# A change to a kernel

A Trainium2 kernel in raw Bass. Each change is traced through the code before it is run; then its result is given, and at the end why.

## The inputs

From the reference program:

~~~python
D_MODEL = 1024
BATCH = 1
SEQ = 256
DEPTH = 1
DA_HEADS = 8
DA_HEAD_DIM = 64
DA_V_DIM = 2 * DA_HEAD_DIM
DA_QK_W = DA_HEADS * 2 * DA_HEAD_DIM
DA_V_W = DA_HEADS * DA_V_DIM
Q_BLOCK = 128
DIL_PAIRS = ((128, 1), (512, 4), (2048, 16))
DIL_HEADS_PER_GROUP = 4
DIL_HEADS = DIL_HEADS_PER_GROUP * len(DIL_PAIRS)
DIL_HEAD_DIM = 64
DIL_W = DIL_HEADS * DIL_HEAD_DIM
DIL_OUT_W = DIL_HEADS_PER_GROUP * DIL_HEAD_DIM
N_BRANCH = 2
IN_COLS = 2 * DA_QK_W + DA_V_W + 3 * DIL_W + N_BRANCH * D_MODEL
ROPE_THETA = 500000.0
ROT_DIM = 16
D_FF = 2816
EPS = 1e-6
NEG = -1e30
N_META = 16
D_HY = 512
HY_GROUPS = 8
HY_SHORT = 3
HY_EMB = 33
HY_BANDS = (HY_EMB - 1) // 2
HY_FFN = 64
HY_TARGET = 1e-2
HY_DECAY_HI = 0.3
HY_DECAY_LO = 1.5
D_RG = 1024
RG_HEADS = 8
RG_HEAD_DIM = D_RG // RG_HEADS
RG_CONV = 4
RG_C = 8.0
PEER_HEADS = 8
N_KEYS = 128
N_EXPERTS = N_KEYS * N_KEYS
D_KEY = 256
D_HALF = D_KEY // 2
PEER_TOPK = 16
PEER_CHUNK = 16
D_IN = 3 * D_HY + 2 * D_RG + 2 * D_MODEL
def setup_inputs(seed=0):
    out = dict(first_inputs(seed))
    for name, value in second_inputs(seed + 1).items():
        if name != "x":
            out[name + "_2"] = value
    return out
def setup_inputs(seed=0):
    import zlib
    import numpy as np
    out = dict(_drawn_inputs(seed))
    spreads = {}
    factors = {'g_final_2': 8.287,
     'g_mix_2': 2.815,
     'b_gate_2': 7.675,
     'hy_conv_b_2': 2.895,
     'hy_b1_2': 2.889,
     'hy_freq_2': 8.0,
     'rg_gate_b_2': 27.47,
     'g_ffn_2': 30.728,
     'rg_conv_b_2': 6.03}
    for name, (base, spread) in spreads.items():
        noise = np.random.default_rng([zlib.crc32(name.encode()), seed]).standard_normal(out[name].shape)
        drawn = base * np.exp(spread * noise) if base else spread * noise
        out[name] = __import__('jax').numpy.asarray(drawn.astype(out[name].dtype))
    for name, factor in factors.items():
        out[name] = (out[name] * factor).astype(out[name].dtype)
    return out
~~~

## The kernel

This version passes the check below. Parts that the changes do not touch are left out, as marked.

~~~python
import math
from contextlib import ExitStack
import numpy as np
import concourse.bass as bass
from concourse import mybir
F32 = mybir.dt.float32
F32R = mybir.dt.float32r
I32 = mybir.dt.int32
U32 = mybir.dt.uint32
BF16 = mybir.dt.bfloat16
ALU = mybir.AluOpType
ACT = mybir.ActivationFunctionType
AX = mybir.AxisListType
P = 128
D = 1024
KT = D // P
T = 256
NM = 16
L = T + NM
FF = 2816
FT = FF // P
EPS = 1e-6
DA_H = 8
DH = 64
DIL = ((1, 64), (4, 64), (16, 64))
DIL_H = 4
# ... lines 27 to 31 left out
HYT = HY // P
# ... lines 33 to 36 left out
PH = 8
NK = 128
NA = 96
N_EARLY = 48
TOPK = 16
# ... lines 42 to 44 left out
NW = 3
CW = 1024
SIX = ("ffn1", "qk", "va", "vd", "ffn2", "rgx", "hyena", "wq")
FIVE = ("rgg", "gl", "rgout", "out2")
STAGES = [
    ("ffn1", 3 * FT), ("qk", 28), ("va", KT), ("vd", KT), ("gates", 16), ("proj_b", 2), ("proj_a", 8),
    ("out1", 8), ("ffn2", 3 * FT), ("rgx", 8), ("hyena", 12), ("rggate", 4), ("rgg", 8), ("gl", 16),
    ("hyout", 4), ("rgout", 8), ("out2", 8), ("wq", 16), ("experts", 2 * NK),
# ... lines 53 to 57 left out
def _split_plan():
    by, hi, lo, before, slot = [], [], [], [], []
    turn, kind = 0, None
    made = {"hi": 0, "pool": 0, "dve": 0}
    for name, n in STAGES:
        for r in range(n):
            c = START[name] + r
            who = "pool"
            if name in ("proj_b", "rggate", "hyout"):
                who = None
            elif name in FIVE:
# ... lines 69 to 75 stand in the diff
            if who:
                made["hi"] += 1
                made[who] += 1
            was, kind = kind, SIX if name in SIX else FIVE if name in FIVE else kind if not who else None
            turn = 3 if kind != was else turn
            slot.append(turn % (2 * NW) if kind == SIX else (0, 1, 2, 6, 7)[turn % 5] if kind == FIVE else r % NW if name == "experts" else c % NW)
            turn += who is not None
            by.append(who)
            hi.append(made["hi"])
            lo.append(made[who] if who else None)
            same = [b for b in range(c) if by[b] and slot[b] == slot[c] and (b >= START["experts"]) == (name == "experts")]
            before.append(same[-1] if same else None)
    return by, hi, lo, before, slot
# ... lines 89 to 97 left out
COL, N_COLS = {}, 0
# ... lines 99 to 110 left out
def build(nc, x_d, meta_d, pos_d, stream_d, cols_d, w1_d, w2_d, w3_d, zt_d, decay_d, dft_d, idft_d, mask_d, sq_d, keys_d, out_d):
    with ExitStack() as ctx:
# ... lines 113 to 116 left out
        def over(name, under, at, shape):
            return nc.alloc_sbuf_tensor_at(name, shape, dtype=F32R, offset=place[under] + 4 * at)
        def sem(name):
            return ctx.enter_context(nc.semaphore(name))
        ring = sb("ring", [P, NS, CW])
# ... lines 122 to 126 left out
        ident, swap, ones = square[:, 0, :], square[:, 1, :], square[:, 2, :]
# ... lines 128 to 133 left out
        aux = sb("aux", [P, 6240])
        HI_AT, MORE_AT = NK * T - NW * CW, 14592
        main_hi = over("main_hi", "arena", HI_AT, [P, NW, CW])
        more_hi = over("more_hi", "arena", MORE_AT, [P, NW, CW])
        low_hi = over("low_hi", "arena", 0, [P, 2, CW])
        ring_lo = over("ring_lo", "ring", 0, [P, NS, CW])
        h_parts = over("h_hi", "sq", 0, [P, KT, L]), over("h_lo", "h", 0, [P, KT, L])
        VALUES_AT, MAPS_AT = 9472, 19712
        oa_parts = over("oa_parts", "arena", VALUES_AT, [P, 2, DA_H, T])
        ffn_part = over("ffn_part", "arena", VALUES_AT + 2 * DA_H * T, [P, 2, 2, T])
# ... lines 144 to 150 stand in the diff
                self.base, self.at = base, at
            def take(self, *shape):
                n = int(np.prod(shape))
                piece = self.base[:, self.at:self.at + n]
                self.at += n
                assert self.at <= self.base.shape[1], (self.at, self.base.shape)
                if len(shape) == 2:
                    piece = piece.rearrange("p (a b) -> p a b", a=shape[0])
                if len(shape) == 3:
                    piece = piece.rearrange("p (a b c) -> p a b c", a=shape[0], b=shape[1])
                return piece
        def col(name, n=0):
            at = COL[name] + n
            return cols[:, at:at + 1]
        def split_pair(s, *shape):
            return s.take(*shape), s.take(*shape)
        s = Space(aux)
# ... lines 168 to 170 left out
        QUADS = T // 4
        def pair_of(piece):
            return piece.rearrange("p (t e) -> p t e", t=8)
        s = Space(aux, NW * CW)
        sels = [[s.take(4, NK) for _ in range(2)] for _ in range(2)]
        first_row, first_place, second_key = s.take(T), s.take(T), s.take(T)
        iota = s.take(NK)
        place_hot, row_weight = [pair_of(s.take(128)), pair_of(swap)], [pair_of(s.take(64)), pair_of(small[:, 0:64])]
        io16 = s.take(TOPK)
# ... lines 180 to 190 stand in the diff
        decay = s.take(3, 2, HY)
        kfb, ksum, kdif = s.take(2, HY), s.take(3, HY), s.take(3, HY)
        assert s.at <= HI_AT
        s = Space(arena)
        rope_c, rope_s = s.take(T), s.take(T)
# ... lines 196 to 198 left out
        first = s.at
# ... lines 200 to 207 left out
        dl_p.append(Space(da_p.rearrange("p a b c -> p (a b c)")).take(3, 2, T))
        assert s.at <= HI_AT
# ... lines 210 to 214 left out
        s = Space(arena, first + 4 * T)
# ... lines 216 to 218 left out
        s = Space(arena)
# ... lines 220 to 228 left out
        assert s.at <= HI_AT
        s = Space(arena, 24384 + 4 * T)
# ... lines 231 to 233 left out
        s = Space(arena)
# ... lines 235 to 237 left out
        s = Space(arena, TOP_AT)
        assert N_EARLY <= 88 and N_EARLY % 6 == 0 and NA % 6 == 0 and (NK - 2 - NA) % 6 == 0
# ... lines 240 to 243 left out
        ew = s.take(3, 2, PH * TOPK)
        assert s.at <= HI_AT
        s = Space(arena, TOP_AT)
        cand = s.take(2, PH, PAIRS)
        s = Space(arena, TOP_AT)
# ... lines 249 to 254 left out
        assert s.at <= TOP_AT + 42 * NK
        gates_all = arena[:, :].rearrange("p (e t) -> p e t", t=T)
        landed = [sem(f"landed{i}") for i in range(NS)]
        chunk_done = sem("chunk_done")
# ... lines 259 to 280 left out
        act_gated, act_hi = sem("act_gated"), sem("act_hi")
# ... lines 282 to 294 left out
        rg_gated, rg_tanh, rg_den, rg_sqrt, rg_ready, decay_ready = (
            sem("rg_gated"), sem("rg_tanh"), sem("rg_den"), sem("rg_sqrt"), sem("rg_ready"), sem("decay_ready"))
        merged2_ready = sem("merged2_ready")
        lam_e, sp_ready = sem("lam_e"), sem("sp_ready")
        pq_copied, sc_out, sc_copied = sem("pq_copied"), sem("sc_out"), sem("sc_copied")
        cv_ready, ce_ready, ew_ready, ew_turned, ewt_ready = (
            sem("cv_ready"), sem("ce_ready"), sem("ew_ready"), sem("ew_turned"), sem("ewt_ready"))
        sel_ready, g_token, g_copied, g_gated, late_gated = sem("sel_ready"), sem("g_token"), sem("g_copied"), sem("g_gated"), sem("late_gated")
        gelu_ready, peer_act = sem("gelu_ready"), sem("peer_act")
        stored = sem("stored")
        N_CONST = 8
        def acc(n):
            return ps[:, n // 2, (n % 2) * T:(n % 2 + 1) * T]
        def token_tiles(w):
            return ((P, slice(0, 2)), (NM, slice(2, 3)))[:1 if w == T else 2]
        def rstd(w):
            return ps[:, 7, 0:w]
        def gate_bank(n):
            return ps[:, 4 + n % 2 if n < DA_H else 7 if n == 14 else 6, 0:T]
        def real(buf, k):
            return buf[:, k, NM:L]
        def ffn_up(base, j):
            return base + (1 if j == 0 else 3 * j)
        def ffn_down(base, j):
            return base + (3 * FT - 1 if j == FT - 1 else 3 * j + 4)
        def hi_part(c):
            if c >= START["experts"]:
                return peer_hi[:, SLOT[c], :]
            if SLOT[c] >= 2 * NW:
                return low_hi[:, SLOT[c] - 2 * NW, :]
            return main_hi[:, SLOT[c], :] if SLOT[c] < NW else more_hi[:, SLOT[c] - NW, :]
# ... lines 326 to 337 left out
        def later(n, i, step):
            return i * step + n if step else n
        def expert_u(e):
            return e if e < NA else 2 * NA + (0 if e == NA else 2 * (e - NA) - 1)
        def expert_v(e):
            return NA + e if e < NA else 2 * NK - 1 if e == NK - 1 else 2 * NA + 2 * (e - NA) + 2
        N_PAIRS = (NK - 2 - NA) // 6
        LEAD, AFTER = 3, 2
        def up_to(q):
            if q < 0:
                return N_EARLY
            return N_EARLY + LEAD + (NA - N_EARLY - LEAD - AFTER) * q // (QUADS - 1) if q < QUADS else NA
        def late_before(e):
# ... lines 351 to 356 stand in the diff
        @block.sync
        def _(sp):
            for n in range(KT // 2):
                sp.dma_start(x[:, 2 * n:2 * n + 2, NM:L], x_d[:, 2 * n:2 * n + 2, :]).then_inc(loaded_part[n], 16)
            for c in range(NS):
                sp.dma_start(ring[:, c, :], stream_d[c]).then_inc(landed[c], 16)
            whole = (N_CHUNKS - NS) // NS
            with sp.Fori(0, whole) as i:
                for m in range(NS):
                    sp.wait_ge(chunk_done, i * NS + (m + 1))
                    sp.dma_start(ring[:, m, :], stream_d[bass.ds(i * NS + (NS + m), 1), :, :].rearrange("a p n -> p (a n)")).then_inc(landed[m], 16)
# ... lines 368 to 375 left out
        def _(pool):
            def lo(c, i=0, his=0, los=0):
                if LO[c] > 1:
                    pool.wait_ge(lo_pool, later(LO[c] - 1, i, los))
                pool.wait_ge(hi_ready, later(HI[c], i, his))
                nc.gpsimd.tensor_tensor(ring_lo[:, c % NS, :], ring[:, c % NS, :], hi_part(c).bitcast(F32), ALU.subtract).then_inc(lo_pool, 1)
            def run(c, n):
                with pool.Fori(0, n // NS) as i:
                    for m in range(NS):
                        lo(c + m, i, NS, NS)
                for m in range(n - n % NS, n):
                    lo(c + m)
            def ffn(base, first):
                for r in range(first, 4):
                    lo(base + r)
                with pool.Fori(0, (FT - 2) // 2) as i:
# ... lines 392 to 394 left out
                lo(base + 3 * FT - 1)
# ... lines 396 to 402 left out
            run(START["qk"], START["gates"] - START["qk"])
            run(START["gates"], START["proj_b"] - START["gates"])
            run(START["proj_a"], START["ffn2"] - START["proj_a"])
            ffn(START["ffn2"], 0)
            run(START["rgx"], START["rggate"] - START["rgx"])
            run(START["wq"], START["experts"] - START["wq"])
            pool.wait_ge(lo_pool, LO[START["experts"] - 1])
            pool.wait_ge(x_ready, 8 * 4)
            nc.gpsimd.iota(iota, pattern=[[1, NK]], base=0, channel_multiplier=0, allow_small_or_imprecise_dtypes=True).then_inc(iota_ready, 1)
            pool.wait_ge(iota_ready, 2)
            nc.gpsimd.iota(io16, pattern=[[1, TOPK]], base=0, channel_multiplier=0, allow_small_or_imprecise_dtypes=True).then_inc(iota_ready, 1)
# ... lines 414 to 420 stand in the diff
                for m in range(2, 8):
                    lo(base + expert_u(NA + m), i, 12, 6)
        @block.scalar
        def _(act_e):
# ... lines 425 to 442 left out
            def gained(n, name, half):
                for k in range(KT):
                    if k == 2:
                        root(n, T, half)
                    A(h[:, k, 0:T], acc(k), ACT.Copy, scale=col(name, k)).then_inc(gy_ready, 1)
            def scaled_hi(n, k, name):
                A(h_parts[0][:, k, NM:L], real(x, k), ACT.Copy, scale=col(name, k)).then_inc(h_hi, 1)
                squared_in(n, k, real(x, k))
            def down_squares(n, f, base):
                for b in range(KT // 2):
                    if b < KT // 2 - 1:
                        act_e.wait_ge(y_done, 3 * f + b + 1)
                    else:
                        hi_to(base + 3 * FT + 3)
                        act_e.wait_ge(chunk_done, base + 3 * FT)
                    squared_in(n, 2 * b, acc(2 * b))
                    squared_in(n, 2 * b + 1, acc(2 * b + 1))
            def hi(c, i=0, step=0):
                act_e.wait_ge(landed[c % NS], later(16 * (c // NS + 1), i, step // NS * 16))
                if BEFORE[c] is not None:
                    act_e.wait_ge(chunk_done, later(BEFORE[c] + 1, i, step))
                A(hi_part(c), ring[:, c % NS, :], ACT.Copy).then_inc(hi_ready, 1)
            todo = [0]
            def hi_to(c):
                for n in range(todo[0], c + 1):
                    if BY[n]:
                        hi(n)
                todo[0] = c + 1
            def input_hi(ready, w=T):
                for k in range(KT):
                    act_e.wait_ge(h_ready, ready + k + 1)
                    A(h_parts[0][:, k, L - w:L], h[:, k, L - w:L], ACT.Copy).then_inc(h_hi, 1)
# ... lines 475 to 477 left out
            for k in range(KT):
                if k % 2 == 0:
                    act_e.wait_ge(loaded_part[k // 2], 16)
                A(h_parts[0][:, k, NM:L], real(x, k), ACT.Copy, scale=col("g_pre_ffn1", k)).then_inc(h_hi, 1)
# ... lines 482 to 495 left out
            def ffn(f, base):
                def one(n, buf):
                    act_e.wait_ge(scaled, n)
                    A(silu[:, buf, :], ps[:, 4 + buf, 0:T], ACT.Silu).then_inc(silu_ready, 1)
                def turn(m, i=0, step=0):
                    for r in range(3 * m + 2, 3 * m + 5):
                        hi(base + r, i, 3 * step)
                    act_e.wait_ge(act_ready, i * 2 + (f * FT + m - 1) if step else f * FT + m - 1)
                    one(i * 2 + (f * FT + m + 1) if step else f * FT + m + 1, m % 2)
                if f:
                    hi_to(base + 4)
                one(f * FT + 1, 0)
                hi_to(base + 7)
                one(f * FT + 2, 1)
# ... lines 510 to 520 left out
                with act_e.Fori(0, (FT - plain) // 2) as i:
                    for m in (plain, plain + 1):
                        turn(m, i, 2)
                todo[0] = base + 3 * FT + 2
# ... lines 525 to 543 left out
            for n in range(28):
# ... lines 545 to 547 left out
                A(raw[:, n % 2, :], qk_bank(n)[:, 0:T], ACT.Copy).then_inc(raw_copied, 1)
# ... lines 549 to 553 left out
            for b in range(4):
                A(va[:, b // 2, (b % 2) * 512:(b % 2 + 1) * 512], ps[:, b, :], ACT.Copy, scale=rstd_t[:, b // 2:b // 2 + 1]).then_inc(v_copied, 1)
# ... lines 556 to 566 left out
            for hd in range(DA_H):
# ... lines 568 to 573 left out
                A(da_at[:, hd % 2, :], ps[:, 6, :], ACT.Copy).then_inc(da_tcopied, 1)
# ... lines 575 to 582 left out
            for j in range(DIL_H):
# ... lines 584 to 590 left out
                A(dl_pt[:, :, :, :].rearrange("p a b c -> p a (b c)"), ps[:, 3:6, :], ACT.Copy).then_inc(dl_tcopied, 1)
# ... lines 592 to 601 left out
            for hd in range(DA_H):
                act_e.wait_ge(oa_ready, hd + 1)
                A(oa_parts[:, 0, hd, :], oa[:, hd, :], ACT.Copy).then_inc(oa_hi, 1)
            act_e.wait_ge(gate_copied, 2 * KT)
            A(sg[:, 13:16, :], sg[:, 13:16, :], ACT.Sigmoid).then_inc(sg_ready, 1)
            for n in range(KT):
                hi_to(START["proj_a"] + n + 3)
                act_e.wait_ge(merged_ready, n + 1)
                A(merged_parts[:, 0, n, :], mix_bank(n), ACT.Copy).then_inc(merged_hi, 1)
            for b in range(KT // 2):
# ... lines 612 to 616 left out
                squared_in(3, 2 * b, acc(2 * b))
                squared_in(3, 2 * b + 1, acc(2 * b + 1))
# ... lines 619 to 642 left out
            for n in range(12):
                part = (2, 1, 0)[n // 4] * HYT + n % 4
                act_e.wait_ge(chunk_done, START["hyena"] + n + 1)
                A(hu[:, n, :], in2_bank(RT + n)[:, 0:L], ACT.Identity, scale=col("hy_conv_w_2", 12 + part), bias=col("hy_conv_b_2", part)).then_inc(hy_tap, 1)
                hi_to(min(START["hyena"] + n + 5, START["rggate"] - 1))
            for d in range(2):
                for g in range(2):
# ... lines 650 to 657 left out
                    if d == 0 and g == 0:
                        for n in range(3):
                            act_e.wait_ge(vt_turned, n + 1)
                            A(vt(n)[0:LT[n][1], :], ps[0:LT[n][1], n, :], ACT.Copy).then_inc(vt_ready, 1)
                    hi_to(START["rgg"] + 1 + 2 * d + g)
            def rgg_copy(n):
                act_e.wait_ge(chunk_done, START["rgg"] + n + 1)
                A(gg[:, n, :], side_bank(n)[:, 0:T], ACT.Copy).then_inc(rgg_copied, 1)
# ... lines 666 to 687 left out
            A(gg[:, :, :], gg[:, :, :], ACT.Gelu_apprx_tanh).then_inc(gg_gelu, 1)
            for n in range(16):
# ... lines 690 to 695 left out
                elif n == 12:
                    act_e.wait_ge(rg_ready, 1)
                    A(gg_parts[:, 0, :, :], gg[:, :, :], ACT.Copy).then_inc(gg_hi, 1)
            hi_to(START["rgout"] + 3)
            for n in range(KT):
                hi_to(START["rgout"] + n + 3)
                act_e.wait_ge(merged2_ready, n + 1)
                A(merged2_parts[:, 0, n, :], side_bank(n)[:, 0:T], ACT.Copy).then_inc(merged2_hi, 1)
# ... lines 704 to 714 left out
            def scores_out(g):
                for t in range(2):
                    act_e.wait_ge(sc_out, 2 * g + t + 1)
                    A(sc[:, t, 4 * g:4 * g + 4, :].rearrange("p a b -> p (a b)"), ps[:, 2 * t + g % 2, :], ACT.Copy).then_inc(sc_copied, 1)
            for n in range(16):
                act_e.wait_ge(chunk_done, START["wq"] + n + 1)
                A(pq[:, n, :], wq_bank(n)[:, 0:T], ACT.Copy).then_inc(pq_copied, 1)
                if n and n % 4 == 0:
                    scores_out(n // 4 - 1)
                hi_to(START["wq"] + min(n + 5, 16 + NW - 1))
            scores_out(3)
            base = START["experts"]
            def ahead(e, dst, i=0, step=0):
                n = base + e + 1
                act_e.wait_ge(chunk_done, i * step + n if step else n)
                A(dst, ps[:, 4 + e % 2, 0:T], ACT.Gelu_apprx_tanh).then_inc(gelu_ready, 1)
                hi(base + e + NW, i, step)
            with act_e.Fori(0, N_EARLY // 6 - 1) as i:
                for m in range(6):
                    ahead(m, gates_all[:, bass.ds(i * 6 + m, 1), :].rearrange("p a t -> p (a t)"), i, 6)
            act_e.wait_ge(cv_ready, 2)
            A(ew[:, 2, :, :], ew[:, 2, :, :], ACT.Exp).then_inc(ce_ready, 1)
            for e in range(N_EARLY - 6, N_EARLY):
                ahead(e, gates_all[:, e, :])
            def beside(e):
                at = 4 * joins(e)
                act_e.wait_ge(chunk_done, base + e + 1)
# ... lines 742 to 750 stand in the diff
                act_e.wait_ge(g_token, q + 1)
                e = up_to(q)
                A(gates_all[:, e:NK, 4 * q:4 * q + 4], quad_bank(q).rearrange("p (t e) -> p e t", t=4)[:, e:NK, :], ACT.Copy).then_inc(g_copied, 1)
            for q in range(QUADS):
                for e in range(up_to(q - 1), up_to(q)):
                    beside(e)
                gates_out(q)
            for e in range(up_to(QUADS - 1), NA):
                beside(e)
            with act_e.Fori(0, NA // 6) as i:
                for m in range(6):
                    hi(base + NA + NW + m, i, 6)
            def expert(done, buf):
                act_e.wait_ge(chunk_done, done)
                A(ge_p[:, buf, :], ps[:, 4 + buf, 0:T], ACT.Gelu_apprx_tanh).then_inc(gelu_ready, 1)
            act_e.wait_ge(peer_act, NA)
            expert(base + expert_u(NA) + 1, 0)
            hi(base + 2 * NA + 3)
            expert(base + expert_u(NA + 1) + 1, 1)
            with act_e.Fori(0, N_PAIRS) as i:
                for m in range(2, 8):
                    hi(base + 2 * NA + 2 * m, i, 12)
                    hi(base + 2 * NA + 2 * m + 1, i, 12)
                    act_e.wait_ge(peer_act, i * 6 + (NA + m - 1))
                    expert(i * 12 + (base + expert_u(NA + m) + 1), m % 2)
# ... lines 776 to 781 left out
        def _(dve):
# ... lines 783 to 812 left out
            def scaled_lo(use, k, name):
                dve.wait_ge(h_hi, use * KT + k + 1)
                V.scalar_tensor_tensor(h_parts[1][:, k, NM:L], real(x, k), col(name, k), h_parts[0][:, k, NM:L].bitcast(F32), ALU.mult, ALU.subtract).then_inc(h_lo, 1)
# ... lines 816 to 822 left out
            def input_lo(use, w=T):
                for k in range(KT):
                    dve.wait_ge(h_hi, use * KT + k + 1)
                    V.tensor_tensor(h_parts[1][:, k, L - w:L], h[:, k, L - w:L], h_parts[0][:, k, L - w:L].bitcast(F32), ALU.subtract).then_inc(h_lo, 1)
            def lo(c, i=0, his=0, los=0):
                dve.wait_ge(hi_ready, later(HI[c], i, his))
                V.tensor_tensor(ring_lo[:, c % NS, :], ring[:, c % NS, :], hi_part(c).bitcast(F32), ALU.subtract).then_inc(lo_dve, 1)
            def low_part(parts, whole, n):
                return V.tensor_tensor(parts[:, 1, n, :], whole[:, n, :], parts[:, 0, n, :].bitcast(F32), ALU.subtract)
# ... lines 832 to 850 left out
            def filter_angle(layer):
                dve.wait_ge(flt_pe, layer + 1)
                b, at = COL[("hy_b1_2", "hy_b2_2")[layer]], COL["hy_freq_2"] + layer
                link(V.tensor_scalar(arg[0:FW, :], ps[0:FW, 7, 0:L], cols[0:FW, b:b + 1], cols[0:FW, at:at + 1], ALU.add, ALU.mult))
                reduce_angle(arg[0:FW, :], turn[0:FW, :]).then_inc(flt_arg, 1)
            def ffn(f, base):
                def one(n, done, buf):
                    dve.wait_ge(chunk_done, done)
                    both = ps[:, 4 + buf, :].rearrange("p (a t) -> p a t", a=2)
                    up = ps[:, 4 + buf, T:2 * T]
                    V.tensor_tensor(both, both, rstd_out[:].unsqueeze(1).to_broadcast([P, 2, T]), ALU.mult).then_inc(scaled, 1)
                    dve.wait_ge(silu_ready, n)
                    V.tensor_tensor(up, silu[:, buf, :], up, ALU.mult).then_inc(act_gated, 1)
                    dve.wait_ge(act_gated, n)
                    V.tensor_copy(ffn_act[0][:, buf, :], up).then_inc(act_hi, 1)
                    dve.wait_ge(act_hi, n)
                    V.tensor_tensor(ffn_act[1][:, buf, :], up, ffn_act[0][:, buf, :].bitcast(F32), ALU.subtract).then_inc(act_ready, 1)
                def turn_of(m, i=0, step=0):
                    lo(base + 3 * m + 1, i, 3 * step, step)
                    one(i * 2 + (f * FT + m + 1) if step else f * FT + m + 1, i * 6 + (base + 3 * m + 1) if step else base + 3 * m + 1, m % 2)
                one(f * FT + 1, base + 2, 0)
                lo(base + 4)
                one(f * FT + 2, base + 4, 1)
# ... lines 874 to 881 left out
                with dve.Fori(0, (FT - plain) // 2) as i:
# ... lines 883 to 892 left out
            def between(n):
                if n in (7, 10, 13):
# ... lines 895 to 902 left out
                    V.tensor_tensor(kdif[0:tn, m, :], kfb[0:tn, 0, :], back, ALU.subtract).then_inc(flt_k, 1)
# ... lines 904 to 910 left out
                if n == 25:
                    dve.wait_ge(lam_exp, 2)
                    link(V.tensor_tensor(small[:, 6:7], small[:, 5:6], small[:, 4:5], ALU.subtract))
# ... lines 914 to 1011 left out
            for hd in range(DA_H):
                dve.wait_ge(sub_spread, hd // 2 + 1)
                V.scalar_tensor_tensor(oa[:, hd, :], ot[:, hd, :], col("g_subln"), acc(hd), ALU.mult, ALU.mult).then_inc(oa_ready, 1)
# ... lines 1015 to 1021 left out
            def merged_low(n):
                dve.wait_ge(merged_hi, n + 1)
                V.tensor_tensor(merged_parts[:, 1, n, :], mix_bank(n), merged_parts[:, 0, n, :].bitcast(F32), ALU.subtract).then_inc(merged_lo, 1)
            for n in range(KT):
                link(V.tensor_tensor(merged[:, n, :], acc(n), sg[:, 8 + n, :], ALU.mult))
# ... lines 1027 to 1057 left out
            for n in range(12):
                dve.wait_ge(hy_tap, n + 1)
                src = in2_bank(RT + n)
                part = (2, 1, 0)[n // 4] * HYT + n % 4
                link(V.scalar_tensor_tensor(hu[:, n, 1:L], src[:, 0:L - 1], col("hy_conv_w_2", part), hu[:, n, 1:L], ALU.mult, ALU.add))
                V.scalar_tensor_tensor(hu[:, n, 0:L - 1], src[:, 1:L], col("hy_conv_w_2", 24 + part), hu[:, n, 0:L - 1], ALU.mult, ALU.add).then_inc(hy_conv, 1)
# ... lines 1064 to 1086 left out
            def spectrum(n):
# ... lines 1088 to 1094 left out
                V.tensor_tensor(ys[0:fn, n, 0, :], ys[0:fn, n, 0, :], ure, ALU.subtract).then_inc(ys_ready, 1)
# ... lines 1096 to 1144 left out
            V.tensor_tensor(gg_parts[:, 1, :, :], gg[:, :, :], gg_parts[:, 0, :, :].bitcast(F32), ALU.subtract).then_inc(gg_lo, 1)
# ... lines 1146 to 1148 left out
            for n in range(KT):
                link(V.tensor_tensor(sgl[:, n, :], acc(n), sgl[:, n, :], ALU.mult))
            def merged2_low(n):
                dve.wait_ge(merged2_hi, n + 1)
                V.tensor_tensor(merged2_parts[:, 1, n, :], side_bank(n)[:, 0:T], merged2_parts[:, 0, n, :].bitcast(F32), ALU.subtract).then_inc(merged2_lo, 1)
# ... lines 1154 to 1183 left out
            for t in range(2):
                link(V.tensor_copy(tif[:, t, :, :], tiu[:, t, :, :]))
                pair = tv[:, t, :, :].rearrange("p (h c) k -> p h c k", c=2)
                for i0, i1, js, at in ROWS:
                    ins = V.tensor_tensor(cand[:, t, :, at:at + (i1 - i0) * js].rearrange("p h (i j) -> p h i j", j=js),
# ... lines 1189 to 1193 left out
                V.tensor_tensor(ew[:, 2, t, :].rearrange("p (h k) -> p h k", k=TOPK), cv[:, t, :, :],
                                cv[:, t, :, 0:1].to_broadcast([P, PH, TOPK]), ALU.subtract).then_inc(cv_ready, 1)
# ... lines 1196 to 1210 left out
            link(V.tensor_tensor(place, cijf[:, 2, :, :], off, ALU.subtract))
            link(V.tensor_copy(spot_b[:, 0, :, :].rearrange("p t (k h) -> p t k h", h=PH), row.rearrange("p t (h k) -> p t k h", k=TOPK)))
            link(V.tensor_copy(spot_b[:, 1, :, :].rearrange("p t (k h) -> p t k h", h=PH), place.rearrange("p t (h k) -> p t k h", k=TOPK)))
            for t in range(2):
                keyf = tif[:, t, :, :].rearrange("p (h c) k -> p c k h", c=2)
                link(V.tensor_copy(key_b[:, t, :].rearrange("p (c k h) -> p c k h", c=2, k=TOPK), keyf))
                for c in range(2):
# ... lines 1218 to 1223 left out
                    link(V.tensor_tensor(ew[:, c, t, :].rearrange("p (h k) -> p k h", k=TOPK), hot[:, 0, :, :], hot[:, 1, :, :], ALU.add))
            dve.wait_ge(ce_ready, 1)
            wts = ew[:, 2, :, :].rearrange("p t (h k) -> p (t h) k", k=TOPK)
            link(V.tensor_reduce(small[:, 208:224], wts, AX.X, ALU.add))
            link(V.reciprocal(small[:, 208:224], small[:, 208:224]))
            V.tensor_tensor(wts, wts, small[:, 208:224].unsqueeze(2).to_broadcast([P, 2 * PH, TOPK]), ALU.mult).then_inc(ew_ready, 1)
            base = START["experts"]
            dve.wait_ge(ew_turned, 3)
# ... lines 1232 to 1249 left out
                hot = place_hot[q // 2 % 2][:, t, :].unsqueeze(2).to_broadcast([P, 4, 8, 16])
                row = row_weight[q // 2 % 2][:, t, :].unsqueeze(3).to_broadcast([P, 4, 8, 16])
                V.tensor_tensor(firsts.rearrange("p t (a b) -> p t a b", b=16), row, hot, ALU.mult).then_inc(sel_ready, 1)
            def late(e):
                at = 4 * joins(e)
# ... lines 1255 to 1261 stand in the diff
                t = slice(4 * q, 4 * q + 4)
                e = up_to(q)
                V.tensor_tensor(gates_all[:, 0:e, t], quad_bank(q).rearrange("p (t e) -> p e t", t=4)[:, 0:e, :], gates_all[:, 0:e, t], ALU.mult).then_inc(g_gated, 1)
            def finish(q):
                for e in range(up_to(q - 1), up_to(q)):
                    late(e)
                if q < QUADS:
                    gate_first(q)
            for q in range(QUADS):
                for e in range(up_to(q - 1), up_to(q)):
                    lo(base + e)
                if q % 2 == 0:
                    tables(q // 2)
                select(q)
                if q >= 2:
# ... lines 1277 to 1288 stand in the diff
                n = 2 * FT + e + 1
                V.tensor_copy(peer_part[0][:, buf, :], tile).then_inc(act_hi, 1)
# ... lines 1291 to 1324 stand in the diff
                    dve.wait_ge(y_done, 6 + n // 2 + 1)
                elif n % 2 == 0:
                    dve.wait_ge(chunk_done, N_CHUNKS)
                V.tensor_tensor(real(x, n), real(x, n), acc(n), ALU.add).then_inc(x_ready, 1)
            dve.wait_ge(x_ready, 40)
            norm_in(8, NORMS[8], lambda k: real(x, k), lambda k: real(h, k), T)
        @block.tensor
        def _(pe):
# ... lines 1333 to 1340 left out
            def low(c, i=0, step=0):
                pe.wait_ge(lo_pool if BY[c] == "pool" else lo_dve, later(LO[c], i, step))
            def product(out, c, cols_at, parts, start, stop):
                w_hi, w_lo = hi_part(c)[:, cols_at:cols_at + P], ring_lo[:, c % NS, cols_at:cols_at + P]
                M(out, w_hi, parts[0], start=start, stop=False, skip_group_check=True)
                M(out, w_hi, parts[1], start=False, stop=False, skip_group_check=True)
                return M(out, w_lo, parts[0], start=False, stop=stop, skip_group_check=True)
            def tile(c, out, parts, ready=None):
                low(c)
                for k in range(KT):
                    if ready:
                        pe.wait_ge(ready[0], ready[1] + k + 1)
                    ins = product(out, c, k * P, parts(k), k == 0, k == KT - 1)
# ... lines 1354 to 1358 left out
            def spread(out, column, tn):
                return M(out, column.to_broadcast([tn, P]), ident[0:tn, 0:tn], start=True, stop=True)
# ... lines 1361 to 1399 left out
            def ffn(f, base):
                def half(j, buf, part, i=0, step=0):
                    c = ffn_up(base, j) - 1 + part
                    low(c, i, step)
                    for k in range(KT):
                        if j == 0 and part == 0:
                            pe.wait_ge(h_lo, k + 1)
                        ins = product(ps[:, 4 + buf, part * T:(part + 1) * T], c, k * P, h_real(k), k == 0, k == KT - 1)
                    ins.then_inc(chunk_done, 1)
                def first(j, buf, i=0, step=0):
                    half(j, buf, 0, i, step)
                    half(j, buf, 1, i, step)
                def second(j, buf, begin, end, i=0, step=0):
                    c = ffn_down(base, j)
                    low(c, i, step)
                    for t in range(KT):
                        ins = product(acc(t), c, t * P, (ffn_act[0][:, buf, :], ffn_act[1][:, buf, :]), begin and t % 2 == 0, end)
                        if end and t % 2 and t < KT - 1:
                            ins.then_inc(y_done, 1)
                        if end and t == 6:
# ... lines 1420 to 1422 left out
                    if end:
                        for k in range(2, KT):
                            sum_of(4 * f + 1, k)
                def turn(m, i=0, step=0):
                    pe.wait_ge(act_ready, i * 2 + (f * FT + m - 1) if step else f * FT + m - 1)
                    first(m, m % 2, i, 2 * step)
                    pe.wait_ge(act_ready, i * 2 + (f * FT + m) if step else f * FT + m)
                    second(m - 1, (m - 1) % 2, False, False, i, step)
# ... lines 1431 to 1441 left out
                pe.wait_ge(act_ready, f * FT + 1)
# ... lines 1443 to 1455 left out
                with pe.Fori(0, (FT - plain) // 2) as i:
                    for m in (plain, plain + 1):
                        turn(m, i, 2)
                pe.wait_ge(act_ready, f * FT + FT)
                second(FT - 1, (FT - 1) % 2, False, True)
# ... lines 1461 to 1496 left out
            for n in range(4, 28):
                if n == 5:
                    pe.wait_ge(lam_exp, 1)
                elif n > 5:
# ... lines 1501 to 1543 left out
            for hd in range(DA_H):
# ... lines 1545 to 1550 left out
                for kt in range(2):
                    for q in range(2):
                        ins = nc.tensor.transpose(ps[:, 6, kt * T + q * P:kt * T + (q + 1) * P], da_a[:, hd % 2, q, kt * P:(kt + 1) * P], ident)
# ... lines 1554 to 1567 left out
            for j in range(DIL_H):
# ... lines 1569 to 1573 left out
                for g in range(3):
                    for kt in range(2):
                        for q in range(2):
                            ins = nc.tensor.transpose(ps[:, 3 + g, kt * T + q * P:kt * T + (q + 1) * P], dl_p[j % 2][:, g, q, kt * P:(kt + 1) * P], ident)
# ... lines 1578 to 1585 left out
                for n in range(6):
                    g, kt = n // 2, n % 2
                    at = (DIL_H * g + j) * DH
                    ins = M(ps[r0:r0 + DH, 7, 0:T], vd[:, kt, at:at + DH], dl_pt[:, g, kt, :], start=(n == 0), stop=(n == 5))
# ... lines 1590 to 1598 left out
            for hd in range(DA_H):
                for t in range(2):
                    c = 2 * hd + t
                    ins = spread(acc(hd)[:, t * P:(t + 1) * P], sub_rstd_t[:, c:c + 1], P)
# ... lines 1603 to 1609 left out
            for n in range(KT):
                c = START["proj_b"] + n // 4
                ins = tile_whole(c, acc(n), lambda k: odt[:, k, :], 2, (n % 4) * 2 * P)
                if n % 4 == 3:
                    ins.then_inc(chunk_done, 1)
            for n in range(KT):
                if n >= 4:
                    pe.wait_ge(merged_lo, n - 3)
                elif n == 2:
# ... lines 1619 to 1623 left out
            opening(START["out1"], [acc(0), acc(1)], (True, False), merged_of, merged_hi, merged_lo, 0)
            for n in range(2, KT):
                tile(START["out1"] + n, acc(n), merged_of).then_inc(chunk_done, 1)
# ... lines 1627 to 1649 left out
            for d in range(2):
                w = L if d == 0 else T
                for g in range(2):
                    c = START["rggate"] + 2 * d + g
                    land(c)
                    for t in range(RT):
# ... lines 1656 to 1658 left out
                        elif (n - 4) // RT % 2 == 0:
# ... lines 1660 to 1663 left out
                    if d == 0 and g == 0:
                        pe.wait_ge(vx_ready, HYT)
                        for n, (t0, tn) in enumerate(LT):
                            for c in range(HYT):
                                ins = nc.tensor.transpose(ps[0:tn, n, c * P:(c + 1) * P], hu[:, c, t0:t0 + tn], ident)
# ... lines 1669 to 1704 left out
            for n in range(KT):
                ins = tile_whole(START["hyout"] + n // 2, acc(n), lambda k: hu[:, 4 + k, 0:T], 4, (n % 2) * 4 * P)
# ... lines 1707 to 1746 left out
            base = START["experts"]
            def first(e, i=0, step=0):
                c = base + expert_u(e)
                low(c, i, step)
                for k in range(KT):
                    ins = product(ps[:, 4 + e % 2, 0:T], c, k * P, h_real(k), k == 0, k == KT - 1)
                ins.then_inc(chunk_done, 1)
            def second(e, begin=False, end=False, i=0, step=0):
                c = base + expert_v(e)
# ... lines 1756 to 1762 stand in the diff
            first(0)
            first(1)
            with pe.Fori(0, N_EARLY // 6 - 1) as i:
                for m in range(2, 8):
                    pe.wait_ge(gelu_ready, i * 6 + (m - 1))
                    first(m, i, 6)
# ... lines 1769 to 1780 stand in the diff
                pe.wait_ge(sel_ready, q + 1)
                for m in range(4):
                    ins = M(quad_bank(q)[:, m * P:(m + 1) * P], sels[q % 2][0][:, m, :], sels[q % 2][1][:, m, :], start=True, stop=True)
                ins.then_inc(g_token, 1)
            for q in range(QUADS + 1):
                for e in range(up_to(q - 1), up_to(q)):
                    pe.wait_ge(gelu_ready, e - 1)
                    first(e)
# ... lines 1789 to 1795 stand in the diff
            with pe.Fori(0, NA // 6 - 1) as i:
                for m in range(6, 12):
                    second(m, i=i, step=6)
            first(NA)
            first(NA + 1)
            second(NA)
            with pe.Fori(0, N_PAIRS) as i:
                for m in range(2, 8):
                    pe.wait_ge(gelu_ready, i * 6 + (NA + m - 1))
                    first(NA + m, i, 6)
                    second(NA + m - 1, i=i, step=6)
            second(NK - 1, end=True)
# ... lines 1808 to 1815 left out
def _stream(i):
# ... lines 1817 to 1821 left out
    def mlp(gu, down):
        up = _by_tile(gu)
        return lagged([np.stack([up[j], up[FT + j]]) for j in range(FT)], _by_row(down))
# ... lines 1825 to 1833 left out
    parts = (
# ... lines 1835 to 1837 left out
        + [_by_tile(i["w_proj_b"][0]).reshape(2, 4, P, 2 * P).transpose(0, 2, 1, 3).reshape(2, P, CW)]
# ... lines 1839 to 1841 left out
        + [i["rg_gate_w_2"][0].transpose(0, 1, 3, 2, 4).reshape(4, P, CW)]
        + [_by_tile(rg), _by_tile(gl)]
        + [_by_tile(i["hy_out_2"][0]).reshape(4, 2, P, 4 * P).transpose(0, 2, 1, 3).reshape(4, P, CW)]
# ... lines 1845 to 1848 left out
    assert out.shape == (N_CHUNKS, P, CW), out.shape
# ... lines 1850 to 1920 left out
~~~

## The check

Each version is built for the chip and then run in the instruction-level simulator with its race detector on. The run must end, and the outputs must be finite and agree with the reference within bounds. A version can fail by a data race, a semaphore race, a deadlock, NaN or inf, wrong values, a read of memory that it has not written, or a refusal by the build. The simulator fills memory that was never written with NaN and refuses most reads of bytes that still belong to an earlier tile.

## Change 1, to the kernel above

~~~diff
--- before.py
+++ after.py
@@ -69,7 +69,7 @@
                 who = "dve"
             elif name in ("ffn1", "ffn2") and r >= 4 and r % 3 == 1 or name == "ffn1" and r < 2:
                 who = "dve"
-            elif name == "experts" and N_EARLY <= r < NA:
+            elif name == "experts" and (N_EARLY <= r < NA or NA <= r < 2 * NA and r % 2):
                 who = "dve"
             elif name == "experts" and r >= 2 * NA and (r == n - 1 or r > 2 * NA and r % 2 == 0):
                 who = "dve"
@@ -144,7 +144,7 @@
         merged_parts = over("merged_parts", "arena", MAPS_AT, [P, 2, KT, T])
         merged2_parts = over("merged2_parts", "arena", RT * (2 * L + T), [P, 2, KT, T])
         gg_parts = over("gg_parts", "arena", RT * (3 * L + 2 * T), [P, 2, RT, T])
-        peer_split = over("peer_split", "aux", 0, [P, NW * CW + 4 * T])
+        peer_split = over("peer_split", "aux", 0, [P, NW * CW + 6 * T])
         ps = ctx.enter_context(nc.psum_tensor("ps", [P, 8, 512], F32))
         class Space:
             def __init__(self, base, at=0):
@@ -180,11 +180,11 @@
         row_hot = pair_of(small[:, 64:128])
         weight = rstd_out[:, 0:T]
         spare_f = aux[:, NW * CW:NW * CW + T]
-        s = Space(aux, NW * CW + 4 * T)
+        s = Space(aux, NW * CW + 6 * T)
         ge_p, act_p = s.take(2, T), s.take(2, T)
         s = Space(peer_split)
         peer_hi = s.take(NW, CW)
-        peer_part = split_pair(s, 2, T)
+        peer_part = split_pair(s, 3, T)
         s = Space(arena, 20288)
         zt, w1, w2, w3 = s.take(L), s.take(FW), s.take(FW), s.take(2 * HY)
         arg, turn, hdn = s.take(L), s.take(L), s.take(L)
@@ -351,6 +351,8 @@
             return sum(1 for n in range(N_EARLY, e) if joins(n))
         def joins(e):
             return min(q for q in range(QUADS + 1) if up_to(q) > e)
+        def late_bank(e):
+            return ps[:, 2 + e % 2 if e < NA - AFTER else 4 + e % 2, :]
         def quad_bank(q):
             return ps[:, (6, 7, 0, 1)[q % 4], :]
         block = ctx.enter_context(nc.Block())
@@ -414,7 +416,9 @@
             pool.wait_ge(iota_ready, 3)
             base = START["experts"]
             run(base, N_EARLY)
-            run(base + NA, NA)
+            with pool.Fori(0, NA // 6) as i:
+                for m in (0, 2, 4):
+                    lo(base + NA + m, i, 6, 3)
             lo(base + expert_u(NA))
             lo(base + expert_u(NA + 1))
             with pool.Fori(0, N_PAIRS) as i:
@@ -742,9 +746,9 @@
                 if at < T:
                     ins = A(gates_all[:, e, at:T], ps[:, 4 + e % 2, at:T], ACT.Gelu_apprx_tanh)
                 if at:
-                    if late_before(e) > 1:
+                    if 1 < late_before(e) and e < NA - AFTER:
                         act_e.wait_ge(late_gated, late_before(e) - 1)
-                    ins = A(ps[:, 2 + e % 2, 0:at], ps[:, 4 + e % 2, 0:at], ACT.Gelu_apprx_tanh)
+                    ins = A(late_bank(e)[:, 0:at], ps[:, 4 + e % 2, 0:at], ACT.Gelu_apprx_tanh)
                 ins.then_inc(gelu_ready, 1)
                 hi(base + e + NW)
             def gates_out(q):
@@ -1255,7 +1259,7 @@
                 if at:
                     dve.wait_ge(gelu_ready, e + 1)
                     dve.wait_ge(g_copied, joins(e))
-                    V.tensor_tensor(gates_all[:, e, 0:at], ps[:, 2 + e % 2, 0:at], gates_all[:, e, 0:at], ALU.mult).then_inc(late_gated, 1)
+                    V.tensor_tensor(gates_all[:, e, 0:at], late_bank(e)[:, 0:at], gates_all[:, e, 0:at], ALU.mult).then_inc(late_gated, 1)
             def gate_first(q):
                 dve.wait_ge(g_copied, q + 1)
                 dve.wait_ge(gelu_ready, up_to(q))
@@ -1277,12 +1281,11 @@
                     finish(q - 2)
             for e in range(up_to(QUADS - 1), NA):
                 lo(base + e)
-            for q in range(QUADS - 2, QUADS + 1):
+            for q in range(QUADS - 2, QUADS):
                 finish(q)
             dve.wait_ge(g_gated, QUADS)
-            dve.wait_ge(late_gated, late_before(NA))
             def first_key(e, buf, i=0):
-                n = base + NA + e - 1
+                n = base + NA + e - 2
                 if e >= 2:
                     dve.wait_ge(chunk_done, i * 6 + n)
                 tile = gates_all[:, bass.ds(i * 6 + e, 1), :].rearrange("p a t -> p (a t)") if e >= 2 else gates_all[:, e, :]
@@ -1291,34 +1294,41 @@
                 dve.wait_ge(act_hi, i * 6 + n if e >= 2 else n)
                 V.tensor_tensor(peer_part[1][:, buf, :], tile, peer_part[0][:, buf, :].bitcast(F32), ALU.subtract).then_inc(peer_act, 1)
             def last_first_key(e):
-                dve.wait_ge(chunk_done, base + NA + e - 1)
-                V.tensor_copy(peer_part[0][:, e % 2, :], gates_all[:, e, :]).then_inc(act_hi, 1)
+                dve.wait_ge(chunk_done, base + NA + e - 2)
+                V.tensor_copy(peer_part[0][:, e % 3, :], gates_all[:, e, :]).then_inc(act_hi, 1)
                 dve.wait_ge(act_hi, 2 * FT + e + 1)
-                V.tensor_tensor(peer_part[1][:, e % 2, :], gates_all[:, e, :], peer_part[0][:, e % 2, :].bitcast(F32), ALU.subtract).then_inc(peer_act, 1)
+                V.tensor_tensor(peer_part[1][:, e % 3, :], gates_all[:, e, :], peer_part[0][:, e % 3, :].bitcast(F32), ALU.subtract).then_inc(peer_act, 1)
             first_key(0, 0)
             first_key(1, 1)
+            lo(base + expert_v(1))
+            finish(QUADS)
+            dve.wait_ge(late_gated, late_before(NA))
             with dve.Fori(0, NA // 6 - 1) as i:
                 for m in range(2, 8):
-                    first_key(m, m % 2, i)
+                    first_key(m, m % 3, i)
+                    if m % 2:
+                        lo(base + expert_v(m), i, 6, 3)
             for e in range(NA - 4, NA):
                 last_first_key(e)
-            def expert(tile, n, buf):
+                if e % 2:
+                    lo(base + expert_v(e))
+            def expert(tile, n, buf, part):
                 dve.wait_ge(gelu_ready, n)
                 V.tensor_tensor(act_p[:, buf, :], ge_p[:, buf, :], tile, ALU.mult).then_inc(act_gated, 1)
                 dve.wait_ge(act_gated, n + (2 * FT - NA))
-                V.tensor_copy(peer_part[0][:, buf, :], act_p[:, buf, :]).then_inc(act_hi, 1)
+                V.tensor_copy(peer_part[0][:, part, :], act_p[:, buf, :]).then_inc(act_hi, 1)
                 dve.wait_ge(act_hi, n + 2 * FT)
-                V.tensor_tensor(peer_part[1][:, buf, :], act_p[:, buf, :], peer_part[0][:, buf, :].bitcast(F32), ALU.subtract).then_inc(peer_act, 1)
+                V.tensor_tensor(peer_part[1][:, part, :], act_p[:, buf, :], peer_part[0][:, part, :].bitcast(F32), ALU.subtract).then_inc(peer_act, 1)
             for e in (NA, NA + 1):
                 dve.wait_ge(chunk_done, base + NA + e - 1)
-                expert(gates_all[:, e, :], e + 1, e % 2)
                 if e == NA:
                     lo(base + expert_v(NA))
+                expert(gates_all[:, e, :], e + 1, e % 2, e % 3)
             with dve.Fori(0, N_PAIRS) as i:
                 for m in range(2, 8):
                     lo(base + expert_v(NA + m - 1), i, 12, 6)
                     dve.wait_ge(chunk_done, i * 12 + (base + expert_v(NA + m - 2) + 1))
-                    expert(gates_all[:, bass.ds(i * 6 + (NA + m), 1), :].rearrange("p a t -> p (a t)"), i * 6 + (NA + m + 1), m % 2)
+                    expert(gates_all[:, bass.ds(i * 6 + (NA + m), 1), :].rearrange("p a t -> p (a t)"), i * 6 + (NA + m + 1), m % 2, m % 3)
             lo(base + 2 * NK - 1)
             for n in range(KT):
                 if n % 2 == 0 and n < KT - 2:
@@ -1756,7 +1766,7 @@
                 low(c, i, step)
                 pe.wait_ge(peer_act, later(e + 1, i, step))
                 for t in range(KT):
-                    ins = product(acc(t), c, t * P, (peer_part[0][:, e % 2, :], peer_part[1][:, e % 2, :]), begin and t % 2 == 0, end)
+                    ins = product(acc(t), c, t * P, (peer_part[0][:, e % 3, :], peer_part[1][:, e % 3, :]), begin and t % 2 == 0, end)
                     if end and t % 2 and t < KT - 1:
                         ins.then_inc(y_done, 1)
                 ins.then_inc(chunk_done, 1)
@@ -1769,12 +1779,11 @@
             for e in range(N_EARLY - 4, N_EARLY):
                 pe.wait_ge(gelu_ready, e - 1)
                 first(e)
-                if e == N_EARLY - 3:
-                    pe.wait_ge(ew_ready, 1)
-                    for n in range(3):
-                        for t in range(2):
-                            ins = nc.tensor.transpose(ps[:, 1 + n, t * P:(t + 1) * P], ew[:, n, t, :], ident)
-                        ins.then_inc(ew_turned, 1)
+            pe.wait_ge(ew_ready, 1)
+            for n in range(3):
+                for t in range(2):
+                    ins = nc.tensor.transpose(ps[:, 1 + n, t * P:(t + 1) * P], ew[:, n, t, :], ident)
+                ins.then_inc(ew_turned, 1)
             def four(q):
                 if q >= 4:
                     pe.wait_ge(g_gated, q - 3)
@@ -1789,7 +1798,7 @@
                 if q < QUADS:
                     four(q)
             pe.wait_ge(g_gated, QUADS)
-            pe.wait_ge(late_gated, late_before(NA))
+            pe.wait_ge(late_gated, late_before(NA - AFTER))
             second(0, begin=True)
             for e in range(1, 6):
                 second(e)
~~~

### Trace

1. The hunks, in order.
- `_split_plan`: v chunks with odd r in [96,192) go to "dve"; `LO` counts of `lo_pool` and `lo_dve` shift.
- `peer_split` grows to 3072+6T; `ge_p`, `act_p` move to 3072+6T; `peer_part` gets 3 buffers.
- `late_bank(e)`: banks 2/3 for e<94, banks 4/5 for e=94,95.
- Pool: low parts for r=96+6i+(0,2,4) only.
- ACT `beside`: the `late_gated` wait is dropped for e≥94, and their gelu runs in place.
- DVE: `late` reads `late_bank`; `finish(64)` and the `late_gated` wait move behind `first_key(0)`, `first_key(1)`; `chunk_done` waits are one lower; buffers are `% 3`; odd v `lo` calls are added; `lo(expert_v(NA))` moves ahead of `expert`.
- PE: `second` reads `e % 3`; the `ew` transposes move after `first(47)`; the `late_gated` wait is `late_before(94)`.

2. Space. `ge_p` starts at 3072+1536=4608 and `act_p` ends at 5632 ≤ 6240. `peer_split` ends at 4608. It fits.

3. Aliasing in `aux`. From 3072: `sels` is 4×512, [3072,5120), with `sels[0]` at [3072,4096) and `sels[1]` at [4096,5120). `first_row`, `first_place`, `second_key` take [5120,5888). `peer_part[0]` is [3072,3840) and `peer_part[1]` is [3840,4608). Do the first `peer_part` writes overrun `sels` while `four` reads it? `first_key(0)` still follows `dve.wait_ge(g_gated, QUADS)`. `gate_first(63)` waits `g_copied` 64, which waits `g_token` 64, set by the last matmul of `four(63)`; the Trainium skill, "TensorE: Matmul & The Clock Gate", says matmuls complete in order. So all `sels` reads are done. ACT writes `ge_p` after `peer_act ≥ NA`, later still.

4. Pool counts. NS is left out; loop steps of 6 with `step // NS * 16` and static `c % NS` need NS to divide 6. Pool lows are r=96,98,…,190, that is 48. `lo(base+96+m, i, 6, 3)`: HI steps 6 per trip, LO steps 3, over 16 trips; the last is r=96+90+4=190. The pool's next, `expert_u(96)`=192, takes its LO from the plan. Consistent.

5. DVE low order. The plan's dve sequence is r=48..95, 97, 99, …,191, 194, …. The code gives `lo(expert_v(1))`=97; the loop has m=3,5,7 giving 99,101,103 plus 6i for i=0..14, the last being 187,185,183 in rising order up to 103+84=187; e=93,95 give 189,191; then `expert_v(96)`=194. The order matches, with los=3.

6. PE low waits. `second` calls `low(c, i, step)`, and `low` is `pe.wait_ge(lo_pool if … else lo_dve, later(LO[c], i, step))`. The loop is unchanged: `second(m, i=i, step=6)` for m=6..11, 15 trips. Before, all six chunks per trip were pool chunks, so LO stepped 6. Now each semaphore advances 3 per trip, yet the wait still steps 6. `ffn` passes its `step` to match its split (`first(m, …, 2 * step)`, `second(…, step)`), which confirms that `step` in `low` counts low parts and not chunks. The hunk at 1756 shows `low(c, i, step)` as unchanged context, and `later(e + 1, i, step)` needs 6 for `peer_act`.

7. Running it. Let Lp be the pool count after r=47, so r=96+2k has LO=Lp+k+1. Let Ld be the dve count after r=95, so r=97+2k has LO=Ld+k+1.
- Trip 0: m=6, r=102, waits Lp+4, correct; all six waits are right.
- Trip 1: m=6, real chunk r=108, e=12; it needs Lp+7 and waits Lp+4+6=Lp+10, the low of r=114.
- The pool's low of r=114 waits `hi_ready ≥ HI[114]`. ACT's `hi` of r=114 waits `chunk_done ≥ BEFORE+1`. The slot is `r % NW`, so BEFORE is r=111 and the wait is `chunk_done ≥ base+112`. In the ACT loop `hi(base+NA+NW+m, i, 6)`, r=114 is i=2, m=3 (static r=102, BEFORE 99, wait base+100+12=base+112). That agrees.
- PE has finished r=107, so `chunk_done`=base+108, and only PE increments it in the printed lines. PE stands at r=108 waiting for Lp+10.
- ACT makes hi of r=108,109,110 (needing base+106,107,108) and stops at r=111 (base+109). The pool reaches r=110, count Lp+8 < Lp+10. `lo_pool` has no other producer.
The cycle is PE → `lo_pool` → `hi_ready` → `chunk_done` → PE, on every schedule, at e=12.

8. Is something met earlier? The transposes first. They write banks 1–3 after `first(47)`, which writes bank 5. DVE waits `ew_turned ≥ 3` and then runs `lo(base+48)`, which `first(48)` needs, so no cycle arises: `ew_ready` needs `ce_ready`, and ACT's Exp precedes `ahead(42..47)`. That Exp follows `ahead(41)`, needing `first(41)` only. `first(44..47)` need `gelu_ready`, which follows `cv_ready`; DVE gives that without the transposes. `beside(e)` writes banks 2/3 only when `at` > 0: up_to(0)=51, so e=48..50 have joins 0, and e=51 joins at q=2 (51+43·2//63=52). That write follows `gates_out(1)`, behind `select`, behind DVE's use of the transposes. DVE's reads at lines 1232–1249 are left out.

9. e=94,95. up_to(63)=51+43=94, so both join at q=64, at=256. ACT waits `chunk_done ≥ base+e+1` and runs the gelu in place in bank 4 or 5; ScalarE reads and writes fp32 PSUM, which is legal by the access table of the Trainium skill, "PSUM — Partial Sum Buffer". The dropped wait guarded banks 2/3, which these two no longer touch. `first(95)` writes bank 5 after `gelu_ready ≥ 94`, while ACT works in bank 4. DVE `late(e)` waits `gelu_ready ≥ e+1`. PE `second(0..)` writes `acc(0..7)`, banks 0–3, after `g_gated ≥ 64` and `late_gated ≥ late_before(94)`, which covers every DVE read of banks 0–3; ACT's reads of quad banks precede `gate_first`. Banks 4/5 are next written by `first(NA)`, after `second(95)` needs `peer_act ≥ 96`, which follows the moved `late_gated` wait. Closed.

10. `first_key(0)`, `(1)` read rows 0 and 1 of `gates_all`, written by `gate_first` and covered by `g_gated ≥ 64`. `lo(97)` waits for hi of r=97, issued in `beside(94)`, needing only `chunk_done ≥ base+95`. `finish(64)` waits `gelu_ready` 96, which needs `first(95)`, which needs `lo(95)`, already issued. `finish(62)` and `(63)` are as before. No earlier cycle.

11. Buffer reuse. `first_key(e)` overwrites buffer e%3, last read by `second(e-3)`, chunk r=96+e-3, done at base+96+e-2: this is the new n. For e=2 it is base+96, met after `first(95)`. In the loop, (6i+m)%3=m%3 on both sides. For e=3: DVE waits base+97 (`second(0)`), then `lo(99)` needs hi 99, needing base+97. It runs. In the tail, 96%3=0 keeps (96+m)%3=m%3, and the waits there cover e-2, stronger than needed.

12. Weighing. Space, aliasing, the in-place gelu and the three-way buffers close on printed waits. The PE loop's wait on low parts steps 6 while both producers now step 3; trip 0 passes and trip 1 waits for a count that depends on PE's own progress. This is certain on every schedule and nothing printed fails before it. The forecast is a deadlock at `second(6, i=1)`.

Verdict before the run: it deadlocks (chance of passing: 3 in 100).

### Result

The version deadlocked.

~~~text
DeadlockException: Deadlock detected!
simulate(): machine quiescent with 7 timeline(s) still parked — deadlock:
  Core 0: PE waits for PL, PL waits for ACT, ACT waits for PE.
  The program has branches, so an instruction said to be still to come may never run.
  Core 0: PE is stuck at I-13978 (RegisterAlu, just before kernel.py:1355): lo_pool (Sem108) is 256 and must be >= 258. PL I-642 (TensorTensor, kernel.py:383) adds 1 on each pass of its loop, and PL is stuck in that loop at I-656; 10 more instructions would add to it.
  Core 0: PL is stuck at I-656 (TensorTensor, kernel.py:383): hi_ready (Sem107) is 395 and must be >= 397. ACT I-2745 (Activation, kernel.py:468) adds 1 on each pass of its loop, and ACT is stuck in that loop at I-2745; 18 more instructions would add to it.
  Core 0: ACT is stuck at I-2745 (Activation, kernel.py:468): chunk_done (Sem106) is 402 and must be >= 403. PE I-14003 (Matmult, kernel.py:1357) adds 1 on each pass of its loop, and PE is stuck in that loop at I-13978; 21 more instructions would add to it.
  Core 0: SP is stuck at I-14662 (FusedRegOps, just before kernel.py:369): chunk_done (Sem106) is 402 and must be >= 403. PE I-14003 (Matmult, kernel.py:1357) adds 1 on each pass of its loop, and PE is stuck in that loop at I-13978; 21 more instructions would add to it.
  Core 0: DVE is stuck at I-14707 (FusedRegOps, just before kernel.py:1293): chunk_done (Sem106) is 402 and must be >= 403. PE I-14003 (Matmult, kernel.py:1357) adds 1 on each pass of its loop, and PE is stuck in that loop at I-13978; 21 more instructions would add to it.
~~~

## Trying a fix

Steps 6 and 7 found this: PE's `lo_pool` at 256 is Lp+8, the demanded 258 is Lp+10, and `chunk_done` 402 is base+108. The low wait in `second` must advance 3 below `NA` on either semaphore; `peer_act` and the `N_PAIRS` loop must keep 6.

~~~diff
--- before.py
+++ after.py
@@ -1764,5 +1764,5 @@
             def second(e, begin=False, end=False, i=0, step=0):
                 c = base + expert_v(e)
-                low(c, i, step)
+                low(c, i, step // 2 if e < NA else step)
                 pe.wait_ge(peer_act, later(e + 1, i, step))
                 for t in range(KT):
~~~

Chunk 108 now waits Lp+7 = 255, already reached, and odd chunks wait for their own `lo_dve` count. Calls with `step` 0 stay static, and the last loop, with e from 97, keeps 6. The risk is a fault hidden beyond trip 1: the moved `lo(base + expert_v(NA))` needs `chunk_done` base+192, which `second(95)` reaches without it, and the three buffers keep their `% 3` residues through the tail. No space changes. A pass is likely. Chance of passing: 90 in 100.

The patched version passed the check.

The run confirms that a low step of 3 below `NA` and 6 above lets every engine reach the end with outputs in bounds; the patched version was not run on a chip. The patch cures the fault and gives up no part of the change: the split, the three buffers and the moved waits stay. It adds no wait. No hunk was tested alone, and the printed lines show no other wait to mend.

## Why change 1 failed

A looped wait that is to follow its producer from trip to trip must step by what its own semaphore gains per trip. A larger step asks for later increments, and deadlocks where these depend on the waiter. The rule comes from `later(n, i, step)`, which adds `i * step`, against the three `lo` calls per trip on each producer. Before the change `run(base + NA, NA)` put all six v chunks of a trip on `lo_pool`, so 6 was right. A chip would hang too: the waits cannot be met, a cause that the Trainium skill, "Debugging Trainium Hangs", lists first.

The trace in hindsight. Steps 6 and 7 decided the case. In the message Pool is parked at r=112, the low part after the r=110 that step 7 lets it reach. Step 4 inferred that NS divides 6, its definition being left out, and step 8 rested on left-out DVE reads of the transposes. The failing run stopped at e=12; the patched version ran the tail reuse of step 11 and passed, in the simulator only.

To carry over. When a change alters what a semaphore gains per loop trip, as by moving work between producer engines, recount its increments per trip and compare them with the step in every consumer's looped wait, unchanged lines included. Run trip 1 by hand, since trip 0 hides a wrong step.
